# A change to a kernel

A Trainium2 kernel in Tile. Each change is traced through the code before it is run; then its result is given, and at the end why.

## The inputs

From the reference program:

~~~python
D_MODEL = 1024
BATCH = 1
SEQ = 512
DEPTH = 1
GRID_W = 64
CTX_LEN = 256
HEAD_DIM = 64
A_HEADS = 8
A_KV_HEADS = 2
A_GROUP = A_HEADS // A_KV_HEADS
A_WIDTH = A_HEADS * HEAD_DIM
B_HEADS = 4
B_V_DIM = 2 * HEAD_DIM
B_WIDTH = B_HEADS * B_V_DIM
N_BRANCH = 2
A_Q_COLS = A_HEADS * HEAD_DIM
A_KV_COLS = A_KV_HEADS * HEAD_DIM
B_QK_COLS = B_HEADS * 2 * HEAD_DIM
IN_SPLIT = [A_Q_COLS, A_KV_COLS, A_KV_COLS, B_QK_COLS, B_QK_COLS, B_WIDTH, D_MODEL, D_MODEL]
IN_COLS = sum(IN_SPLIT)
IN_OFFSETS = [int(v) for v in np.cumsum(IN_SPLIT)[:-1]]
ROPE_THETA = 10000.0
AXIS_PAIRS = HEAD_DIM // 4
Q_BLOCK = 128
N_EXPERTS = 32
TOP_K = 4
D_EXPERT = D_MODEL
SWIGLU_LIMIT = 7.0
SWIGLU_ALPHA = 1.702
MOE_BLOCK = 128
N_MOD = 6
EPS = 1e-6
SUBLN_EPS = 1e-5
kernel_name = "hybrid_gqa_diffattn_moe_dit_block"
~~~

The reference program's inputs, by name, type and shape:

~~~text
x: float32 [1, 512, 1024]
c: float32 [1, 1024]
ctx: float32 [1, 256, 1024]
c_ctx: float32 [1024]
w_ada: float32 [1, 1024, 6144]
b_ada: float32 [1, 6144]
norm_attn: float32 [1, 1024]
w_in: float32 [1, 1024, 4352]
q_norm_a: float32 [1, 64]
k_norm_a: float32 [1, 64]
q_norm_b: float32 [1, 64]
k_norm_b: float32 [1, 64]
lambda_q1: float32 [1, 64]
lambda_k1: float32 [1, 64]
lambda_q2: float32 [1, 64]
lambda_k2: float32 [1, 64]
subln_b: float32 [1, 128]
w_oa: float32 [1, 512, 1024]
w_ob: float32 [1, 512, 1024]
w_out: float32 [1, 1024, 1024]
norm_mlp: float32 [1, 1024]
router_w: float32 [1, 1024, 32]
router_b: float32 [1, 32]
w_gate: float32 [1, 32, 1024, 1024]
b_gate: float32 [1, 32, 1024]
w_up: float32 [1, 32, 1024, 1024]
b_up: float32 [1, 32, 1024]
w_down: float32 [1, 32, 1024, 1024]
b_down: float32 [1, 32, 1024]
~~~

## The kernel

This version passes the check below. Parts that the changes do not touch are left out, as marked.

~~~python
import math
from contextlib import ExitStack
import concourse.bass as bass
import concourse.tile as tile
from concourse import mybir
from concourse._compat import with_exitstack
FT = mybir.dt.float32
FR = mybir.dt.float32r
BF = mybir.dt.bfloat16
I32 = mybir.dt.int32
AF = mybir.ActivationFunctionType
OP = mybir.AluOpType
AX = mybir.AxisListType.X
PSUM = bass.MemoryType.PSUM
DRAM = bass.MemoryType.DRAM
T, TC, D, E = 512, 256, 1024, 32
NK = D // 128
# ... lines 18 to 22 left out
FIXED, SMALL, SLOTS = 1, 16, 64
# ... lines 24 to 30 left out
):
    nc = tc.nc
    PE, ACT, DVE, POOL, SP = nc.tensor, nc.scalar, nc.vector, nc.gpsimd, nc.sync
# ... lines 34 to 38 left out
    const = ctx.enter_context(tc.tile_pool(name="const", bufs=1))
    def open_pool(name, side=None, space=None, stack=None):
        s = stack if stack is not None else ctx
# ... lines 42 to 47 left out
    def mm(o, l, r, start, stop):
        PE.matmul(o, l, r, start=start, stop=stop)
    def rep(ap, n):
        return ap[:, None, :].to_broadcast([ap.shape[0], n, ap.shape[1]])
    def col(ap, n):
        return ap[:, :, None].to_broadcast([ap.shape[0], ap.shape[1], n])
    marks = const.tile([128, 2, 128], FT, name="marks")
    SP.dma_start(marks, marks_in.rearrange("p (a q) -> p a q", a=2))
    ident = marks[:, 0]
    identr = const.tile([128, 128], FR, name="identr")
    DVE.tensor_copy(identr, ident)
    before = const.tile([128, 128], BF, name="before")
    DVE.tensor_copy(before, marks[:, 1])
    ones_b = const.tile([128, 128], BF, name="ones_b")
    DVE.memset(ones_b, 1.0)
# ... lines 63 to 65 left out
    POOL.iota(iota_e, pattern=[[1, E]], base=0, channel_multiplier=0, allow_small_or_imprecise_dtypes=True)
    slots1 = const.tile([128, 128], FT, name="slots1")
    POOL.iota(slots1, pattern=[[1, 128]], base=1, channel_multiplier=0, allow_small_or_imprecise_dtypes=True)
    slots2 = const.tile([128, 128], FT, name="slots2")
    POOL.iota(slots2, pattern=[[0, 2], [1, 64]], base=1, channel_multiplier=0, allow_small_or_imprecise_dtypes=True)
# ... lines 71 to 73 left out
    aux = const.tile([128, 2, 4, E], FT, name="aux")
    rkm = const.tile([128, 4, E], FT, name="rkm")
    cap = const.tile([128, E], FT, name="cap")
    def tokens_of(a):
        POOL.iota(a[:, 0], pattern=[[128, 4], [0, E]], base=-T, channel_multiplier=1,
                  allow_small_or_imprecise_dtypes=True)
    tokens_of(aux)
# ... lines 81 to 85 left out
    gv = open_pool("gv", "left", stack=gst)
    wst = ExitStack()
    wp = open_pool("wp", "left", stack=wst)
    acc2 = gv.tile([128, 2, D], FT, name="acc")
    acc = [acc2[:, j] for j in range(2)]
    gm_bc = gv.tile([128, D], FT, name="gm")
    right = ExitStack()
    base = open_pool("base", "right", stack=right)
    gA = [base.tile([128, 4, T], FT, name=f"g{j}") for j in range(2)]
    yA = base.tile([128, 4, T], FT, name="y")
    rsq = base.tile([128, 4, 16], FT, name="rsq")
    gsub = base.tile([128, 1], FT, name="gsub")
    nlam = base.tile([128, 1], FT, name="nlam")
    cp = open_pool("cp", "right", stack=right)
    cTH = cp.tile([128, NK, TC], FR, name="cH")
    cTL = cp.tile([128, NK, TC], FR, name="cL")
    hst = ExitStack()
    hp = open_pool("hp", "right", stack=hst)
    hTH = hp.tile([128, NK, T], FR, name="hTH")
# ... lines 105 to 113 left out
    def widen(stack):
        wide.append(open_pool("wp2", "left", stack=stack))
# ... lines 116 to 122 left out
    def load_raw(ap, a, b):
        raw = block("wraw", a, b, FT, 2)
        SP.dma_start(raw, ap)
        return raw
    def split_w(raw, sub=None, at=None):
        a, b = raw.shape[1], raw.shape[2]
        if at is None:
            h, l = block("wh", a, b, FR, 3), block("wl", a, b, FR, 3)
        else:
            h, l = at[:, 0], at[:, 1]
        ACT.copy(h, raw)
        (sub or DVE).tensor_sub(l, raw, h)
# ... lines 135 to 137 left out
    def rsqrt(pool, v, y, n, bufs=2):
        t = pool.tile([128, n], FT, name=f"rs_t{n}", bufs=bufs)
        DVE.tensor_scalar(y.bitcast(I32), v.bitcast(I32), 1, None, op0=OP.logical_shift_right)
# ... lines 141 to 148 left out
    ps = open_pool("ps0", space=PSUM, stack=pst)
# ... lines 150 to 154 left out
    PE.transpose(p_cols[:, :41], cr, ident[:41, :41])
# ... lines 156 to 161 left out
    DVE.tensor_scalar(s2, s2, 0.5, 0.5, op0=OP.mult, op1=OP.add)
# ... lines 163 to 167 left out
    DVE.reduce_sum(fold, ident.rearrange("p (j m) -> p m j", m=32)[:, 0:2], axis=AX)
    ms = sp.tile([128, 8], FT, name="ms")
    rr = sp.tile([128, 8], FT, name="rr")
    def normalized(src, nt, o, junk):
        v, r = ms[:, o:o + nt], rr[:, o:o + nt]
        for i in range(nt):
            ACT.activation(junk, src[:, i], AF.Square, scale=1.0 / 32.0, accum_out=v[:, i:i + 1])
        DVE.tensor_scalar(v, v, EPS, None, op0=OP.add)
        rsqrt(sp, v, r, nt)
        for i in range(nt):
            DVE.tensor_scalar(src[:, i], src[:, i], r[:, i:i + 1], None, op0=OP.mult)
    def channels(ps, src, nt, k, dst, bufs):
        p = ps.tile([128, 4, 128], FT, name="ptr", bufs=bufs)
        for i in range(nt):
            PE.transpose(p[:, i], src[:, i, k * 128:(k + 1) * 128], ident)
        ACT.copy(dst, p[:, :nt].rearrange("p i t -> p (i t)"))
    def tables():
        chans = sp.tile([128, 8, HD], FT, name="h32", bufs=2)
        SP.dma_start(chans, chans_in.to_broadcast([128, 8 * HD]).rearrange("p (j d) -> p j d", d=HD))
# ... lines 187 to 193 left out
        DVE.reduce_sum(le, lp, axis=AX)
        ACT.activation(le, le, AF.Exp)
        DVE.tensor_sub(nlam, le[:, 1:2], le[:, 0:1])
        DVE.tensor_scalar(nlam, nlam, LAM_INIT, None, op0=OP.subtract)
        for j in range(4):
            POOL.tensor_mul(rope[j][:, 0], rt[:, 0], rep(gains[:, j], 4))
            g2 = gains[:, j].rearrange("p (d two) -> p d two", two=2)
            s4 = rt[:, 1].rearrange("p i (d two) -> p i d two", two=2)
            o2 = rope[j][:, 1].rearrange("p i (d two) -> p i d two", two=2)
            for a in range(2):
                POOL.tensor_mul(o2[:, :, :, a], s4[:, :, :, a], rep(g2[:, :, 1 - a], 4))
# ... lines 205 to 207 left out
    def columns(hf):
        for n in (2 * hf, 2 * hf + 1):
            row = xin[:, n % 2, 0:512] if hf else hraw[6 + n]
            (ACT.copy if n % 2 else DVE.tensor_copy)(row, p_mod[:, n])
            for j in range(4 * n, 4 * n + 4):
                mm(p_mc[:, j], row[:, (j % 4) * 128:(j % 4 + 1) * 128], fold, True, True)
        js = slice(8 * hf, 8 * hf + 8)
        DVE.tensor_add(md[:, js], p_mc[:, js], col(cols[:, 24 + 8 * hf:32 + 8 * hf], 2))
    for hf in range(2):
        raws = []
        for k in range(NK):
            w = w_ada[k * 128:(k + 1) * 128, hf * D:(hf + 1) * D].rearrange("p (o d) -> p o d", o=1)
            if k % 2 == 0:
                raw = sp.tile([128, 1, D], FT, name="araw", bufs=4)
                SP.dma_start(raw, w)
            else:
                raw = load_raw(w, 1, D)
            raws.append(raw)
            if k % 2:
                for n in range(2):
                    for b in (k - 1, k):
                        rows_ = slice(32 * (b % 4), 32 * (b % 4) + 32)
                        PE.matmul(p_mod[rows_, 2 * hf + n], sil32[:, b], raws[b][:, 0, n * 512:(n + 1) * 512],
                                  start=b < 4, stop=b >= 4, skip_group_check=True)
# ... lines 232 to 254 left out
    def modulated(raw, k, w, H, L):
        n = raw.shape[1]
        h = sp.tile([128, 512], FT, name="h32", bufs=2)
        ACT.activation(H, raw, AF.Identity, bias=Bc[:, k, w:w + 1], scale=Ac[:, k, w:w + 1])
        POOL.tensor_scalar(h[:, :n], raw, Ac[:, k, w:w + 1], Bc[:, k, w:w + 1], op0=OP.mult, op1=OP.add)
        DVE.tensor_sub(L(), h[:, :n], H)
    hTL = []
    def low(k):
        hTL.append(hp.tile([128, T], FR, name=f"l{k}"))
# ... lines 264 to 268 left out
    def product3(p, h, l, wh, wl, first, last):
        mm(p, h, wh, first, False)
        mm(p, h, wl, False, False)
        mm(p, l, wh, False, last)
    def product3g(p, wh, wl, h, l, first, last):
        mm(p, wh, h, first, False)
        mm(p, wl, h, False, False)
        mm(p, wh, l, False, last)
    late = []
    def flush(n=0):
        while len(late) > n:
# ... lines 280 to 288 left out
    def project(ps, ws, width, tiles, done, each, lag=1, then=None):
        out = None
        for i in tiles:
# ... lines 292 to 295 left out
            late.append(done(i, p))
# ... lines 297 to 299 left out
    def qk_post(pp, p, nh, j, i, is_q, bufs=2):
        n = nh * HD
        src = p[:, :n]
        sq = pp.tile([128, 512], FT, name="sq", bufs=bufs)
        ACT.activation(sq[:, :n], src, AF.Square, scale=0.125)
        v = pp.tile([128, nh], FT, name=f"v{nh}", bufs=2)
        DVE.reduce_sum(v, sq[:, :n].rearrange("p (h d) -> p h d", d=HD), axis=AX)
        DVE.tensor_scalar(v, v, EPS, None, op0=OP.add)
        r = pp.tile([128, nh], FT, name=f"y{nh}", bufs=2)
        rsqrt(pp, v, r, nh)
        s3 = src.rearrange("p (h d) -> p h d", d=HD)
# ... lines 311 to 322 left out
        S = rope[j][:, 1, i].rearrange("p (d two) -> p d two", two=2)
# ... lines 324 to 328 left out
    def split2(dst, src, sub):
        ACT.copy(dst[:, :, 0], src)
        sub.tensor_sub(dst[:, :, 1], src, dst[:, :, 0])
    def heads_transposed(ps, src, dst, i):
        for hh in range(2):
            pt = ps.tile([128, 4, 128], FR, name="ptr", bufs=2)
            for h in range(4):
                PE.transpose(pt[:, h], src[:, 4 * hh + h].rearrange("p a d -> p (a d)"), identr)
            ACT.copy(dst[:, 4 * hh:4 * hh + 4, i * 128:(i + 1) * 128], pt)
    pj = ExitStack()
    ps = open_pool("psA", space=PSUM, stack=pj)
    p_kva, pks = [], []
    for _ in range(3):
        pk = ps.tile([128, 2, 256], FT, name="pk", bufs=3)
        mm(pk.rearrange("p i c -> p (i c)"), before[:, 0:1].to_broadcast([128, 128]),
           ones_b[:, 0:1].to_broadcast([128, 512]), True, False)
        p_kva += [pk[:, 0], pk[:, 1]]
        pks.append(pk)
    w_kva = []
    for kc in range(4):
        w_kva.append(split_w(raw_kva[kc], at=sp.tile([128, 2, 2, 256], FR, name="araw", bufs=4)))
# ... lines 350 to 365 left out
    QTA = [base.tile([128, 4, T], FR, name=f"g{2 + j}") for j in range(2)]
    KHA = ap_.tile([128, 2, T + TC], FR, name="KHA")
    KLA = ap_.tile([128, 2, T + TC], FR, name="KLA")
    VAs = ap_.tile([128, 6, 2, 128], FR, name="VAs")
    pp = open_pool("pp", "right", stack=pj)
    def qa_done(i, p):
        o = qk_post(pp, p, 8, 0, i, True)
        q2 = pp.tile([128, 8, 2, HD], FR, name="q2", bufs=2)
        split2(q2, o, DVE)
        def pe():
            for hh in range(2):
                pt = ps.tile([128, 4, 128], FR, name="ptr", bufs=2)
                for h in range(4):
                    PE.transpose(pt[:, h], q2[:, 4 * hh + h].rearrange("p a d -> p (a d)"), identr)
                ACT.copy(QTA[hh][:, :, i * 128:(i + 1) * 128], pt)
        return pe
    def kva_done(t):
# ... lines 383 to 385 left out
        sq = pp.tile([128, 2, 2, HD], FT, name="sq", bufs=2, padded_shape=[128, 2, 4, HD])
# ... lines 387 to 390 left out
        DVE.reduce_sum(v, sq, axis=AX)
        v = v.rearrange("p i h -> p (i h)")
        DVE.tensor_scalar(v, v, EPS, None, op0=OP.add)
        r = pp.tile([128, 2, 2], FT, name="y4", bufs=2)
        rsqrt(pp, v, r.rearrange("p i h -> p (i h)"), 4)
        o = pp.tile([128, 2, 2, HD], FT, name="qr", bufs=2, padded_shape=[128, 2, 4, HD])
        DVE.tensor_mul(o, s4, r[:, :, :, None].to_broadcast([128, 2, 2, HD]))
        if t == 2:
            DVE.tensor_mul(o, o, gains[:, None, 1:2].to_broadcast([128, 2, 2, HD]))
        else:
            halves = [a.rearrange("p i h (d two) -> p i h d two", two=2) for a in (sq, o)]
            S = rope[1][:, 1, i:i + 2].rearrange("p i (d two) -> p i d two", two=2)
            for a in range(2):
                DVE.tensor_mul(halves[0][:, :, :, :, a], halves[1][:, :, :, :, 1 - a],
                               S[:, :, None, :, a].to_broadcast([128, 2, 2, HD // 2]))
            DVE.tensor_mul(o, o, rope[1][:, 0, i:i + 2, None, :].to_broadcast([128, 2, 2, HD]))
            DVE.tensor_add(o, o, sq)
        k2s = []
        for b in range(2):
            o4 = o[:, b, :, None, :].to_broadcast([128, 2, 2, HD])
            k2 = pp.tile([128, 2, 2, 2, HD], FR, name="k2", bufs=4)
            ACT.copy(k2[:, 0], o4)
            POOL.tensor_sub(k2[:, 1], o4, k2[:, 0])
            k2s.append(k2)
        def pe(b):
            pt = ps.tile([128, 2, 2, 128], FR, name="ptr", bufs=2)
            for hl in range(2):
                for h in range(2):
                    PE.transpose(pt[:, hl, h], k2s[b][:, hl, h].rearrange("p a d -> p (a d)"), identr)
            ts = slice((i + b) * 128, (i + b + 1) * 128)
            ACT.copy(KHA[:, :, ts], pt[:, 0])
            ACT.copy(KLA[:, :, ts], pt[:, 1])
# ... lines 423 to 425 left out
    for i in range(4):
# ... lines 427 to 431 left out
        late.append(qa_done(i, p))
# ... lines 433 to 451 left out
    fill = gates(lambda m: ps.tile([128, T], FT, name="pp", bufs=3) if m <= 1 else ps.tile([128, T], FT, name="pg", bufs=1),
# ... lines 453 to 458 left out
    ps = open_pool("psB", space=PSUM, stack=at)
    def scores(ps, tp, q_of, kh, kl, rs, P, sm):
        S = ps.tile([128, 768], FT, name="S", bufs=2, padded_shape=[128, 1024])
        for n0, n1 in ((0, 512), (512, 768)):
            mm(S[:, n0:n1], q_of[0], kh[:, n0:n1], True, False)
            mm(S[:, n0:n1], q_of[1], kl[:, n0:n1], False, True)
        mx = tp.tile([128, 1], FT, name="mx", bufs=4)
        DVE.reduce_max(mx, S, axis=AX)
# ... lines 467 to 469 left out
    def p_transposed(ps, Ps, kp):
        pt = ps.tile([128, 2, 256], FT, name="pt", bufs=2)
        for a in range(2):
            for qi in range(2):
                kt = 2 * kp + a
                PE.transpose(pt[:, a, qi * 128:(qi + 1) * 128], Ps[qi][:, kt * 128:(kt + 1) * 128], ident)
        return pt
    class UnitA:
        def __init__(self, qp, h):
            self.qp, self.h, self.kv, self.P, self.t = qp, h, h // 4, [], []
        def scores(self, qi):
            i, h = self.qp * 2 + qi, self.h
            P = tp.tile([128, 768], FT, name="P", bufs=6)
# ... lines 483 to 488 left out
            self.P.append(P)
        def transpose(self, kp):
            pt = p_transposed(ps, self.P, kp)
            H = tp.tile([128, 2, 256], FR, name="ptH", bufs=3)
            L = tp.tile([128, 2, 256], FR, name="ptL", bufs=3)
            ACT.copy(H, pt)
            DVE.tensor_sub(L, pt, H)
            self.t.append((H, L))
        def values(self, kp):
            if kp == 0:
                self.yp = ps.tile([128, 256], FT, name="yp", bufs=1, padded_shape=[128, 512])
            H, L = self.t[kp]
            for a in range(2):
                kt = 2 * kp + a
                mm(self.yp, VAs[:, kt, self.kv], H[:, a], kt == 0, False)
                mm(self.yp, VAs[:, kt, self.kv], L[:, a], False, kt == 5)
# ... lines 505 to 511 left out
    for n_unit, u in enumerate([UnitA(qp, h) for qp in range(2) for h in range(8)] + [None]):
# ... lines 513 to 540 left out
    KTB = bp.tile([128, 8, T + TC], FR, name="KTB")
# ... lines 542 to 545 left out
    ps = open_pool("psD", space=PSUM, stack=pj)
    def kb_done(i, p):
        o = qk_post(pp, p, 8, 3, i, False)
        k2 = pp.tile([128, 8, 2, HD], FR, name="q2", bufs=2)
# ... lines 550 to 561 left out
    def ada_rest(a, j, k):
        raw = load_raw(w_ada[k * 128:(k + 1) * 128, (2 + j) * D:(3 + j) * D].rearrange("p (o d) -> p o d", o=1), 1, D)
        DVE.scalar_tensor_tensor(a, raw[:, 0], sil[:, k, 0:1], a, op0=OP.mult, op1=OP.add)
    def ada_end(p, a, scale):
        for n in range(2):
            ns = slice(n * 512, (n + 1) * 512)
            mm(p[:, ns], ones_f, a[:, ns], True, True)
            ACT.activation(a[:, ns], p[:, ns], AF.Copy, scale=scale)
    ada_begin(acc[0], 0)
    ada_begin(acc[1], 1)
    ada_begin(gm_bc, 3)
    ada_todo = [(a, j, k) for k in range(NK) for a, j in ((acc[0], 0), (acc[1], 1), (gm_bc, 3))]
# ... lines 574 to 578 left out
    QBt = cp.tile([128, 4, 512], FT, name="cH")
# ... lines 580 to 582 left out
    gB = [base.tile([128, 4, T], FT, name=f"g{2 + j}") for j in range(2)]
    fill = gates(lambda m: ps.tile([128, T], FT, name="pg", bufs=1) if m > 1 else ps.tile([128, T], FT, name="pp", bufs=6),
# ... lines 585 to 606 left out
    ps = open_pool("psE", space=PSUM, stack=pe_)
# ... lines 608 to 610 left out
    yB = cp.tile([128, 4, T], FT, name="cL")
    def queries(u):
        h, i0 = u.h, 2 * u.qp
        q4 = QBt[:, i0:i0 + 2, h * 128:(h + 1) * 128].rearrange("p i (m d) -> p m i d", m=2)
        qds = [tp.tile([128, 2, 2, 2, HD], FR, name=f"qd{hl}", bufs=1) for hl in range(2)]
        for m in range(2):
            q_dup = q4[:, m, :, None, :].to_broadcast([128, 2, 2, HD])
            ACT.copy(qds[0][:, m], q_dup)
            POOL.tensor_sub(qds[1][:, m], q_dup, qds[0][:, m])
        def pe():
            u.q = []
            for hl in range(2):
                QT = tp.tile([128, 2, 256], FR, name=f"qt{hl}", bufs=2)
                pq = ps.tile([128, 4, 128], FR, name="pt", bufs=2)
                for j in range(4):
                    PE.transpose(pq[:, j], qds[hl][:, j // 2, j % 2].rearrange("p a d -> p (a d)"), identr)
                ACT.copy(QT.rearrange("p m t -> p (m t)"), pq.rearrange("p i t -> p (i t)"))
                u.q.append(QT)
        return pe
    class UnitB:
        def __init__(self, h, qp):
            self.h, self.qp, self.P, self.t, self.pm = h, qp, [], [], []
        def scores(self, qi, m):
            i, h = self.qp * 2 + qi, self.h
            P = tp.tile([128, 768], FT, name="P", bufs=4)
# ... lines 636 to 643 left out
            self.pm.append(P)
            if m:
# ... lines 646 to 649 left out
                self.P.append(self.pm[0])
        def transpose(self, kp):
            pt = p_transposed(ps, self.P, kp)
            F = tp.tile([128, 2, 256], FT, name="ptF", bufs=2)
            ACT.copy(F, pt)
            self.t.append(F)
        def values(self, kp):
            for a in range(2):
                kt = 2 * kp + a
                mm(yp, VBt[:, kt, self.h * 128:(self.h + 1) * 128], self.t[kp][:, a], kt == 0, kt == 5)
        def end(self):
# ... lines 661 to 664 left out
            def pe():
                for qi in range(2):
                    i = qp * 2 + qi
                    mm(pv[:, 4 * h + i:4 * h + i + 1], sq[:, qi * 128:(qi + 1) * 128], ones_f[:, 0:1], True, True)
                if qp:
                    subln(h)
            late.append(pe)
    def subln(h):
# ... lines 673 to 678 left out
        def pe():
            p = ps.tile([128, T], FT, name="pt", bufs=2)
            for i in range(4):
                mm(p[:, i * 128:(i + 1) * 128], t[:, i:i + 1].to_broadcast([128, 128]), ident, True, True)
            DVE.scalar_tensor_tensor(yB[:, h], yB[:, h], gsub, p, op0=OP.mult, op1=OP.mult)
        late.append(pe)
    def merge_a(m, p):
        g = gA[m // 4][:, m % 4]
        DVE.scalar_tensor_tensor(g, g, 1.0, p, op0=OP.add, op1=OP.mult)
    yst = ExitStack()
    opened = {}
    def halves(name, src, sub):
        H, L = (opened["yp"].tile([128, 4, T], FR, name=name + c) for c in "HL")
        for k in range(4):
            ACT.copy(H[:, k], src[:, k])
            sub.tensor_sub(L[:, k], src[:, k], H[:, k])
        return H, L
    def filler(gate):
        yield from gate
# ... lines 698 to 700 left out
        acc.append(ac.tile([128, D], FT, name="ac"))
        ada_begin(acc[2], 2)
        yield from out_products(lambda m: ps.tile([128, T], FT, name="pg", bufs=1), w_oa, *halves("yA", yA, DVE),
# ... lines 704 to 708 left out
    for j, u in enumerate(units + [None]):
# ... lines 710 to 744 left out
    for k in range(NK):
        ada_rest(acc[2], 2, k)
# ... lines 747 to 750 left out
    for a, scale in ((acc[0], 0.5), (acc[1], 1.0)):
        ada_end(ps.tile([128, D], FT, name="S", bufs=2), a, scale)
    mTH, mTL = [], []
    def merge_b(m, p):
        a, b = gA[m // 4][:, m % 4], gB[m // 4][:, m % 4]
        DVE.scalar_tensor_tensor(b, b, 1.0, p, op0=OP.add, op1=OP.mult)
        DVE.tensor_add(b, b, a)
        if m % 4 == 3:
            j = m // 4
            h = base.tile([128, 4, T], FR, name=f"g{j}")
            l = base.tile([128, 4, T], FR, name="g2") if j else cp.tile([128, 4, T], FR, name="cH")
            for k in range(4):
                ACT.copy(h[:, k], gB[j][:, k])
                DVE.tensor_sub(l[:, k], gB[j][:, k], h[:, k])
            mTH.append(h)
            mTL.append(l)
    for _ in out_products(lambda m: ps.tile([128, 768], FT, name="S", bufs=2, padded_shape=[128, 1024])[:, :T],
                          w_ob, yBH, yBL, merge_b, DVE):
        pass
    yst.close()
    pe_.close()
    ex, f1 = ExitStack(), ExitStack()
    rp = open_pool("rp", "right", stack=right)
    fp = open_pool("fp", "right", stack=f1)
    ps = open_pool("psM", space=PSUM, stack=ex)
    braw = fp.tile([96, D], FT, name="hT", bufs=2)
    for j, b in enumerate((b_gate, b_up, b_down)):
        POOL.dma_start(braw[32 * j:32 * j + 32], b[0])
    x1s = [rp.tile([128, 2, D], FT, name=f"x1{j}") for j in range(2)]
    x1 = [x1s[i // 2][:, i % 2] for i in range(4)]
# ... lines 781 to 787 stand in the diff
    rb = fp.tile([128, E], FT, name="rb")
    POOL.dma_start(rb, router_b.to_broadcast([128, E]))
    bias = rp.tile([128, 2, D], FR, name="bias")
    DVE.memset(bias[64:128, 1].bitcast(FT), 0.0)
    sel = rp.tile([128, 2, E], FR, name="sel")
    DVE.memset(sel.bitcast(FT), 0.0)
    for j in range(0, 128, 32):
        DVE.tensor_copy(sel[j:j + 32, j // 64], identr[j:j + 32, j:j + 32])
    auxs = rp.tile([128, 4, E, 4], FR, name="auxs")
    DVE.memset(auxs.bitcast(FT), 0.0)
    DVE.tensor_copy(auxs[:, :, :, 0], aux[:, 0])
    rkms = rp.tile([128, 4, E], FT, name="rkms")
    perm = rp.tile([128, E], I32, name="perm")
    ties = rp.tile([128, E], FT, name="ties")
    POOL.iota(ties, pattern=[[-1, E]], base=E - 1, channel_multiplier=0, allow_small_or_imprecise_dtypes=True)
    for e in range(FIXED):
        POOL.memset(ties[:, e:e + 1], -1e5 * (e + 1))
    groups = rp.tile([128, 4], FT, name="groups")
    POOL.memset(groups, 0.0)
    for g in range(4):
        POOL.memset(groups[32 * g:32 * g + 32, g:g + 1], 1.0)
    diag = rp.tile([128, E], FT, name="diag")
    for g in range(4):
        DVE.tensor_copy(diag[32 * g:32 * g + 32], marks[32 * g:32 * g + 32, 0, 32 * g:32 * g + 32])
    xg = []
    for b, n in enumerate((D, 512)):
        t = rp.tile([128, n], FT, name=f"xg{b}")
        POOL.memset(t, 0.0)
        xg.append(t)
# ... lines 817 to 819 left out
            DVE.tensor_scalar(b, b, 1.0, None, op0=OP.add)
        o = 64 * (j % 2)
        ACT.copy(bias[o:o + 32, j // 2], b)
        DVE.tensor_sub(bias[o + 32:o + 64, j // 2], b, bias[o:o + 32, j // 2])
    rws = fp.tile([128, NK, E], FT, name="rws")
    mods = fp.tile([128, 2, NK], FT, name="mods")
    h2s, hTs = {}, {}
    def router_weights():
        pc = ps.tile([128, D], FT, name="py", bufs=1)[:, 0:2 * NK].rearrange("p (a k) -> p a k", a=2)
        for a, v in enumerate((sc_bc, sh_bc)):
            for k in range(NK):
                PE.transpose(pc[:, a, k:k + 1], v[0:1, k * 128:(k + 1) * 128], ident[:1, :1])
        DVE.tensor_copy(mods, pc)
        pb = ps.tile([128, D], FT, name="py", bufs=1)[:, 512:512 + E]
        for k in range(NK):
            mm(pb, mods[:, 1, k:k + 1].to_broadcast([128, 128]), rw[:, k], k == 0, k == NK - 1)
        DVE.tensor_add(rb, rb, pb)
        DVE.tensor_mul(rws, rw, col(mods[:, 0], E))
    def channels_x1(i, n):
        if n == 0:
            hTs[i] = fp.tile([128, NK, 128], FT, name="hT", bufs=2)
        pt = ps.tile([128, NK, 128], FT, name="pt", bufs=1)
        for k in range(4 * n, 4 * n + 4):
            PE.transpose(pt[:, k], x1[i][:, k * 128:(k + 1) * 128], ident)
# ... lines 844 to 850 stand in the diff
        xi, h2, hT = x1[i], h2s[i], hTs[i]
        ms = fp.tile([128, 1], FT, name="ms2", bufs=2)
        r = fp.tile([128, 1], FT, name="r1", bufs=2)
        DVE.scalar_tensor_tensor(ms, sqs[:, i, 0:1], EPS, sqs[:, i, 1:2], op0=OP.add, op1=OP.add)
        rsqrt(fp, ms, r, 1)
        DVE.scalar_tensor_tensor(h2, h2, r, sh_bc, op0=OP.mult, op1=OP.add)
        (ACT if i == 3 else POOL).dma_start(h2d[i * 128:(i + 1) * 128], h2)
        POOL.dma_start(out2[i * 128:(i + 1) * 128], xi)
        lg = fp.tile([128, E], FT, name="lg", bufs=2)
        mk = fp.tile([128, E], FT, name="mk", bufs=2)
        m8 = fp.tile([128, 8], FT, name="m8", bufs=2)
        def transposes():
            channels_x1(i, 1)
        def logits():
            py = ps.tile([128, D], FT, name="py", bufs=1)
            pl = py[:, 0:E]
            for k in range(NK):
                mm(pl, hT[:, k], rws[:, k], k == 0, k == NK - 1)
            DVE.scalar_tensor_tensor(lg, pl, r, rb, op0=OP.mult, op1=OP.add)
            DVE.max(m8, lg)
            gt = fp.tile([128, E], FT, name="gt", bufs=2)
            eq = fp.tile([128, E], FT, name="eq", bufs=2)
            need = fp.tile([128, 1], FT, name="need", bufs=2)
            DVE.tensor_scalar(gt, lg, m8[:, 3:4], None, op0=OP.is_gt)
            DVE.tensor_scalar(eq, lg, m8[:, 3:4], None, op0=OP.is_equal)
            DVE.reduce_sum(need, gt, axis=AX)
            DVE.tensor_scalar(need, need, -1.0, 4.0, op0=OP.mult, op1=OP.add)
            sc = fp.tile([128, E], FT, name="scn", bufs=2)
# ... lines 879 to 882 left out
            masks.append(mkb)
            DVE.tensor_add(mk, gt, eq)
        def ranks():
            pr = ps.tile([128, D], FT, name="py", bufs=1)[:, 512:512 + E]
            mm(pr, before, masks[i], True, i == 0)
            for j in range(i):
                mm(pr, ones_b, masks[j], False, j == i - 1)
            nv = fp.tile([128, 1], FT, name="nv", bufs=2)
            DVE.tensor_scalar(nv, m8[:, 0:1], -1.0, None, op0=OP.mult)
            ex = fp.tile([128, E], FT, name="ex", bufs=2)
            ACT.activation(ex, lg, AF.Exp, bias=nv)
            DVE.tensor_mul(ex, ex, mk)
            sm = fp.tile([128, 1], FT, name="sme", bufs=2)
            DVE.reduce_sum(sm, ex, axis=AX)
            DVE.reciprocal(sm, sm)
            DVE.tensor_scalar(aux[:, 1, i], ex, sm, None, op0=OP.mult)
            DVE.scalar_tensor_tensor(rkm[:, i], pr, 1.0, mk, op0=OP.add, op1=OP.mult)
# ... lines 900 to 905 left out
    sqs = fp.tile([128, 4, 2], FT, name="sqs")
    ws = out_group(0)
    for n in range(2):
        ns = slice(n * 512, (n + 1) * 512)
        for i in range(4):
            p = ps.tile([128, D], FT, name=("pg", "pu")[i % 2], bufs=1)[:, ns]
# ... lines 912 to 922 left out
            if n == 0 and i == 0:
                ada_end(ps.tile([128, D], FT, name="py", bufs=1), acc[2], 1.0)
                DVE.scalar_tensor_tensor(sc_bc, sc_bc, 1.0, nm, op0=OP.add, op1=OP.mult)
            if n == 0 and i == 3:
                ws = out_group(1)
            t = fp.tile([128, 512], FT, name="xt", bufs=2)
            DVE.tensor_mul(t, p, ga_bc[:, ns])
            DVE.tensor_add(x1[i][:, ns], x1[i][:, ns], t)
            ACT.activation(t, x1[i][:, ns], AF.Square, scale=1.0 / 32.0, accum_out=sqs[:, i, n:n + 1])
            if n:
                scaled(i, 1)
                stages.append(routed(i))
                if i:
                    stages[i - 1][1]()
            else:
                if i:
                    expert_bias(i - 1)
                if i == 2:
                    router_weights()
    wst.close()
    xp = open_pool("xp", "left", stack=ex)
    LARGE = E - FIXED - SMALL
    seq = []
    for j in range(E // 2):
        seq += [(j - 1 if j else None, False), (LARGE + j, True)]
    mats = [(w, e) for e in range(2) for w in (w_gate, w_up, w_down)]
    mats += [(w, e + a) for e in range(2, E, 2) for w in (w_gate, w_up, w_down) for a in range(2)]
# ... lines 950 to 957 stand in the diff
    def weights_of(w, e, cs):
        rows = slice(cs * 256, (cs + 1) * 256)
        if e < FIXED:
            return w[e, rows].rearrange("(p a) f -> p a f", p=128)
        if e not in number:
            r = seq[e][0]
            number[e] = nc.values_load(perm[0:1, r:r + 1], engines=[mybir.EngineType.SP], min_val=0, max_val=E - 1,
                                       skip_runtime_bounds_check_because="a permutation of the experts' numbers")
        return w[bass.ds(number[e], 1), rows].rearrange("o (p a) f -> p (o a) f", p=128)
    def fetch(n=len(order)):
        while free and at_block[0] < n:
            i = at_block[0]
            at_block[0] += 1
            place_of_block[i] = free.pop(0)
            pool, tag = places[place_of_block[i]]
            raws[i] = pool.tile([128, 2, D], FT, name=tag)
            (POOL if 8 <= i < 12 else SP).dma_start(raws[i], weights_of(*order[i]))
    def used_up(i):
        free.append(place_of_block[i])
        if i >= len(places) or at_block[0] >= len(places):
            fetch()
    def ahead(n=BEFORE):
        while len(split) < n and at_split[0] < len(to_split):
            i, a = to_split[at_split[0]]
            if i not in raws:
                return
            wh = xp.tile([128, D], FR, name="wh", bufs=BEFORE + 1)
            ACT.copy(wh, raws[i][:, a])
            wl = xp.tile([128, D], FR, name="wl", bufs=BEFORE)
            DVE.tensor_sub(wl, raws[i][:, a], wh)
            split[i, a] = wh, wl
# ... lines 989 to 1004 stand in the diff
        r, small = seq[e]
        pi = ps.tile([128, NK, 128], FT, name="pt", bufs=1)[:, 0, 0:4]
# ... lines 1007 to 1013 stand in the diff
            DVE.tensor_scalar(ix, pi[:, 0:1], float(T), None, op0=OP.add)
        if e:
            DVE.reduce_sum(w, pi[:, 1:3], axis=AX)
        else:
            DVE.tensor_copy(w, pi[:, 1:2])
        place[e] = ix, w
    def by_place(t, small):
        return t.rearrange("t (n d) -> (t n) d", n=2) if small else t
    def gathered(e):
        small = seq[e][1]
        POOL.indirect_dma_start(
# ... lines 1025 to 1033 stand in the diff
    for j in range(4):
        mm(counts, ones_b, masks[j], j == 0, j == 3)
    key = fp.tile([128, E], FT, name="key")
    DVE.scalar_tensor_tensor(key, counts, float(E), ties, op0=OP.mult, op1=OP.add)
    DVE.tensor_copy(cap, counts)
    tmp = fp.tile([128, E], FT, name="tmp")
    own = fp.tile([128, 1], FT, name="own")
    DVE.tensor_mul(tmp, key, diag)
    DVE.reduce_sum(own, tmp, axis=AX)
    less = xp.tile([128, E], BF, name="less")
    DVE.tensor_scalar(less, key, own, None, op0=OP.is_lt)
    DVE.tensor_scalar(tmp, key, own, None, op0=OP.is_gt)
    rank = fp.tile([128, 1], FT, name="rank")
    DVE.reduce_sum(rank, tmp, axis=AX)
    blocks = xp.tile([128, 4, E], FT, name="blocks")
    halvesr = xp.tile([128, 2, E], FR, name="halvesr")
    at = fp.tile([128, E], FT, name="at")
# ... lines 1051 to 1075 stand in the diff
    gm2 = ep.tile([128, 512], FT, name="gm2")
    spread = [ep.tile([128, 2, 3, SLOTS], FR, name=f"spread{j}") for j in range(2)]
    for n in range(2):
        POOL.tensor_copy(gm2[64 * n:64 * n + 64], gm_bc[64 * n:64 * n + 64, n * 512:(n + 1) * 512])
        POOL.memset(spread[n].bitcast(FT), 0.0)
    parts_by = [1, 1, 2, 2, 2, 2, 3, 4]
    def product(p, X, w, e, hooks):
        small = seq[e][1]
        for k in range(NK):
            if k in hooks:
                hooks[k]()
            i, a = block_of[id(w), e, k // 2], k % 2
            if small:
                for n in range(2):
                    PE.matmul(p[64 * n:64 * n + 64], X[:, k], raws[i][:, a, n * 512:(n + 1) * 512], start=False, stop=True,
                              skip_group_check=True)
                if a:
                    used_up(i)
                ahead(parts_by[k])
            else:
                ahead(1)
                wh, wl = split.pop((i, a))
                for lhs, rhs in ((X[0], wh), (X[1], wh), (X[0], wl)):
                    for n in range(2):
# ... lines 1100 to 1109 stand in the diff
            X = ep.tile([128, NK, SLOTS], FT, name=name + "S")
            ACT.copy(X.rearrange("p (n c) t -> p n c t", n=2), pt[:, 0:4].rearrange("p c (n t) -> p n c t", n=2))
# ... lines 1112 to 1125 stand in the diff
            if j != 1:
                both[0] = ps.tile([128, 2, 512], FT, name="py", bufs=1)
            p = both[0][:, j % 2]
            s = spread[(e // 2) % 2]
            if j == 0:
                POOL.tensor_copy(s[:, :, 1], halvesr[:, :, r:r + 1].to_broadcast([128, 2, SLOTS]))
            for n in range(2):
                rows = s[:, u].rearrange("p g c -> p (g c)")[:, 64 - 64 * n:192 - 64 * n]
                mm(p, rows, bias[:, j // 2, n * 512:(n + 1) * 512], n == 0, n == 1)
            return p
        p = ps.tile([128, D], FT, name=("pg", "pu")[results[0] % 2], bufs=1)
        results[0] += 1
        rows = (halvesr[:, u, r:r + 1] if e else sel[:, u, 0:1]).to_broadcast([128, 128])
        for n in range(2):
            ns = slice(n * 512, (n + 1) * 512)
            mm(p[:, ns], rows, bias[:, j // 2, ns], True, False)
        return p
    X, G, A = {}, {}, {}
    def name_of(e):
        return "gS" if seq[e][1] else "gL"
    def gate(e, hooks={}):
        p = result(e, 0)
        product(p, X[e], w_gate, e, hooks)
        G[e] = ep.tile([128, p.shape[1]], FT, name=name_of(e))
        ACT.activation(G[e], p, AF.Gelu_apprx_sigmoid)
    def up(e, hooks={}):
        p = result(e, 1)
        product(p, X[e], w_up, e, hooks)
        DVE.tensor_scalar(p, p, LIMIT + 1.0, 1.0 - LIMIT, op0=OP.min, op1=OP.max)
        DVE.scalar_tensor_tensor(G[e], G[e], G_MAX, p, op0=OP.min, op1=OP.mult)
    def down(e, hooks={}):
        p = result(e, 2)
        product(p, A[e], w_down, e, hooks)
        small = seq[e][1]
        y = ep.tile([128, p.shape[1]], FT, name=name_of(e))
        DVE.scalar_tensor_tensor(y, p, place[e][1], gm2 if small else gm_bc, op0=OP.mult, op1=OP.mult)
        POOL.indirect_dma_start(
            out=by_place(out2, small), out_offset=bass.IndirectOffsetOnAxis(ap=place[e][0][:, 0:1], axis=0),
# ... lines 1164 to 1170 stand in the diff
    def hot(e):
        if e < E:
            ohs[e] = one_hot(e)
    def place_of(e):
        if e < E:
            placed(e, ohs.pop(e))
            gathered(e)
    def places_counted():
        pr = ps.tile([128, NK, 128], FT, name="pt", bufs=1)[:, 0, 0:E]
        mm(pr, ones_b, less, True, True)
        few, over = (ep.tile([128, E], FT, name=n) for n in ("few", "over"))
        DVE.tensor_scalar(few, pr, 4.0 * LARGE - 0.5, None, op0=OP.is_gt)
        DVE.tensor_scalar(over, pr, 4.0 * (E - FIXED) - 0.5, None, op0=OP.is_lt)
        DVE.tensor_mul(few, few, over)
        DVE.tensor_scalar(few, few, float(SLOTS - 128), 128.0, op0=OP.mult, op1=OP.add)
        DVE.tensor_sub(over, cap, few)
        DVE.tensor_copy(cap, few)
        cm = ep.tile([128, 1], FT, name="cm")
        DVE.reduce_max(cm, over, axis=AX)
        DVE.tensor_scalar(cm, cm, 0.0, None, op0=OP.max)
# ... lines 1191 to 1197 stand in the diff
        down(0, {1: lambda: input_of(2), 4: lambda: act_of(1)})
        down(1, {3: lambda: input_of(3)})
        for l in range(2, E, 2):
            gate(l, {0: lambda: hot(l + 2), 3: lambda: place_of(l + 2), 4: lambda: hot(l + 3), 7: lambda: place_of(l + 3)})
            gate(l + 1)
            up(l)
            up(l + 1, {5: lambda: act_of(l)})
            down(l, {1: lambda: input_of(l + 2), 5: lambda: act_of(l + 1)})
            down(l + 1, {3: lambda: input_of(l + 3)})
    ex.close()
    right.close()
    count = nc.values_load(cmax[0:1, 0:1], min_val=0, max_val=T)
    with tc.If(count > 0):
        vs = ExitStack()
        vp = open_pool("vp", stack=vs)
        ps = open_pool("psI", space=PSUM, stack=vs)
        xT = vp.tile([128, NK, T], FT, name="xT")
        acc = vp.tile([128, 4, D], FT, name="accv")
        POOL.memset(acc, 0.0)
        Wov = vp.tile([128, 4, E], FT, name="Wov")
        DVE.tensor_tensor(Wov, rkm, rep(cap, 4), op=OP.is_gt)
        DVE.tensor_mul(Wov, Wov, aux[:, 1])
        now = vp.tile([128, 1], FT, name="now")
        DVE.memset(now, 0.0)
        for i in range(4):
# ... lines 1223 to 1225 left out
            for k in range(NK):
                PE.transpose(p[:, k], t[:, k * 128:(k + 1) * 128], ident)
            ACT.copy(xT[:, :, i * 128:(i + 1) * 128], p)
        with tc.For_i(0, E, 1) as e:
# ... lines 1230 to 1235 left out
            for j, b in enumerate((b_gate, b_up, b_down)):
                SP.dma_start(gb[:, j], b[0][bass.ds(e, 1)].to_broadcast([128, D]))
            m = vp.tile([128, E], FT, name="vm")
            DVE.tensor_scalar(m, iota_e, now, None, op0=OP.is_equal)
            DVE.tensor_scalar(now, now, 1.0, None, op0=OP.add)
            for i in range(4):
# ... lines 1242 to 1246 left out
                for j, wt in enumerate((gw, uw)):
                    p = ps.tile([128, D], FT, name=f"vp{j}")
                    for n in range(2):
                        ns = slice(n * 512, (n + 1) * 512)
                        for k in range(NK):
                            mm(p[:, ns], xT[:, k, i * 128:(i + 1) * 128], wt[:, k, ns], k == 0, k == NK - 1)
                    t = vp.tile([128, D], FT, name=f"vg{j}")
                    DVE.tensor_add(t, p, gb[:, j])
                    gu.append(t)
# ... lines 1256 to 1263 left out
                for k in range(NK):
                    PE.transpose(p[:, k], u[:, k * 128:(k + 1) * 128], ident)
# ... lines 1266 to 1268 left out
                for n in range(2):
                    ns = slice(n * 512, (n + 1) * 512)
                    for k in range(NK):
                        mm(p[:, ns], aT[:, k], dw[:, k, ns], k == 0, k == NK - 1)
                DVE.tensor_add(u, p, gb[:, 2])
                DVE.scalar_tensor_tensor(acc[:, i], u, wc, acc[:, i], op0=OP.mult, op1=OP.add)
        for i in range(4):
            DVE.tensor_mul(acc[:, i], acc[:, i], gm_bc)
            POOL.dma_start(out2[i * 128:(i + 1) * 128], acc[:, i], accum_op=OP.add)
# ... lines 1278 to 1293 left out
def kernel(**inputs):
# ... lines 1295 to 1311 left out
    for name, a in feed:
        arrays[f"in_{name}_dram"] = a
        args.append(nc.dram_tensor(f"in_{name}_dram", a.shape, _mybir.dt.from_np(a.dtype), kind="ExternalInput").ap())
    for i, (shape, dtype) in enumerate(_OUTS):
        dt = _mybir.dt.from_np(_np.dtype(dtype))
        args.append(nc.dram_tensor(f"out_{i}_dram", shape, dt, kind="ExternalOutput").ap())
# ... lines 1318 to 1320 left out
    got = tuple(r.results[0][f"out_{i}_dram"] for i in range(len(_OUTS)))
    return got[0]
~~~

## The check

Each version is built for the chip and then run in the instruction-level simulator with its race detector on. The run must end, and the outputs must be finite and agree with the reference within bounds. A version can fail by a data race, a semaphore race, a deadlock, NaN or inf, wrong values, a read of memory that it has not written, or a refusal by the build. The simulator fills memory that was never written with NaN and refuses most reads of bytes that still belong to an earlier tile. Tile gives a tile its slot at its first write; tiles of one tag take their slots in the order in which the code first writes them, while other ready work may be reordered; a deadlock over slots is found when the kernel is built. The race detector takes semaphore waits and drains, with what follows from them, as order. Queue order serves between TensorE's matmuls and transposes, except in the row-tile case below; on another engine it does not order a compute instruction's write after an earlier compute instruction's read, whatever the distance. It also counts as data races, when nothing orders them, two engines on one PSUM bank and 32-partition quadrant, reads included; two matmuls from different row tiles of one tiling mode into one bank and quadrant; and two Pool instructions in which different Q7 cores both read or both write the same 16 partitions, the cores being counted from each operand's start partition. A wait on an engine's compute instruction covers its earlier compute instructions. Most reads of SBUF or PSUM bytes last written under another tensor's name are refused, padding included.

## Change 1, to the kernel above

~~~diff
--- before.py
+++ after.py
@@ -781,7 +781,7 @@
     for i in range(4):
         POOL.dma_start(x1[i], x2[i * 128:(i + 1) * 128])
     ga_bc, sh_bc, sc_bc = acc
-    nm = fp.tile([128, D], FT, name="h2", bufs=2)
+    nm = fp.tile([128, D], FT, name="h2", bufs=3)
     POOL.dma_start(nm, norm_mlp.to_broadcast([128, D]))
     rw = fp.tile([128, NK, E], FT, name="rw")
     POOL.dma_start(rw, router_w[0].rearrange("(k p) e -> p k e", p=128))
@@ -844,7 +844,7 @@
         ACT.copy(hTs[i][:, 4 * n:4 * n + 4], pt[:, 4 * n:4 * n + 4])
     def scaled(i, n):
         if n == 0:
-            h2s[i] = fp.tile([128, D], FT, name="h2", bufs=2)
+            h2s[i] = rp.tile([128, 2, D], FT, name="raw2")[:, 0] if i == 3 else fp.tile([128, D], FT, name="h2", bufs=3)
         ns = slice(n * 512, (n + 1) * 512)
         (DVE if i == 3 and n else POOL).tensor_mul(h2s[i][:, ns], x1[i][:, ns], sc_bc[:, ns])
     def routed(i):
@@ -950,8 +950,8 @@
     order = [(w, e, cs) for w, e in mats for cs in range(4)]
     to_split = [(i, a) for i, (w, e, cs) in enumerate(order) if not seq[e][1] for a in range(2)]
     block_of = {(id(w), e, cs): i for i, (w, e, cs) in enumerate(order)}
-    places = [(rp, f"raw{j}") for j in range(3)] + [(base, "y"), (cp, "cL"), (base, "g3"), (base, "g0"), (base, "g1"),
-              (cp, "cH"), (base, "g2"), (rp, "x10"), (gv, "acc"), (rp, "x11")]
+    places = [(rp, "raw0"), (rp, "raw1"), (base, "y"), (cp, "cL"), (base, "g3"), (base, "g0"), (base, "g1"), (cp, "cH"),
+              (base, "g2"), (rp, "x10"), (gv, "acc"), (rp, "x11"), (rp, "raw2")]
     number, raws, split = {}, {}, {}
     at_block, at_split, BEFORE = [0], [0], 4
     free, place_of_block = list(range(len(places))), {}
@@ -989,16 +989,32 @@
             at_split[0] += 1
             if a:
                 used_up(i)
+    def every_other(src, k):
+        return src[:, k // 2 * 256:k // 2 * 256 + 256].rearrange("p (c a) -> p a c", a=2)[:, k % 2]
     place = {}
+    x0 = ps.tile([128, D], FT, name="pg", bufs=1)
+    for n in range(2):
+        mm(x0[:, n * 512:(n + 1) * 512], before[:, 0:1].to_broadcast([128, 128]),
+           ones_b[:, 0:1].to_broadcast([128, 512]), True, False)
+    oh0 = []
+    def first_input(i):
+        oh0.append(xp.tile([128, 128], FT, name=f"oh{i}"))
+        DVE.tensor_scalar(oh0[i], slots1, rkm[:, i, 0:1], None, op0=OP.is_equal)
+        for k in range(NK):
+            PE.matmul(x0[:, k * 128:(k + 1) * 128], every_other(h2s[i], k), oh0[i], start=False, stop=i == 3,
+                      skip_group_check=True)
     with tc.high_priority(300):
         stages[3][0]()
         stages[2][2]()
+        for i in range(3):
+            first_input(i)
         stages[3][1]()
         stages[3][2]()
+        first_input(3)
     def one_hot(e):
-        oh = xp.tile([128, 4, 128], FR if e else FT, name="oh", bufs=1)
+        oh = xp.tile([128, 4, 128], FR, name="oh", bufs=1)
         r, small = seq[e]
-        of = (rkms[:, :, r:r + 1] if e else rkm[:, :, 0:1]).to_broadcast([128, 4, 128])
+        of = rkms[:, :, r:r + 1].to_broadcast([128, 4, 128])
         DVE.tensor_tensor(oh, rep(slots2 if small else slots1, 4), of, op=OP.is_equal)
         return oh
     def placed(e, oh):
@@ -1007,7 +1023,7 @@
         ix = xp.tile([128, 1], I32, name="ix", bufs=6)
         w = xp.tile([128, 1], FT, name="wsl", bufs=6)
         for i in range(4):
-            mm(pi if e else pi[:, 0:2], oh[:, i], auxs[:, i, r] if e else aux[:, :, i, 0], i == 0, i == 3)
+            mm(pi if e else pi[:, 0:2], oh[:, i] if e else oh0[i], auxs[:, i, r] if e else aux[:, :, i, 0], i == 0, i == 3)
         if small:
             DVE.scalar_tensor_tensor(ix, pi[:, 0:1], 2.0, none, op0=OP.mult, op1=OP.add)
         else:
@@ -1025,9 +1041,7 @@
             out=xg[e % 2], out_offset=None, in_=by_place(h2d, small),
             in_offset=bass.IndirectOffsetOnAxis(ap=place[e][0][:, 0:1], axis=0),
             bounds_check=(2 * T if small else T) - 1, oob_is_err=False)
-    ada_end(ps.tile([128, D], FT, name="pg", bufs=1), gm_bc, 1.0)
-    placed(0, one_hot(0))
-    gathered(0)
+    ada_end(ps.tile([128, NK, 128], FT, name="pt", bufs=1).rearrange("p k t -> p (k t)"), gm_bc, 1.0)
     fetch(2)
     srt = ps.tile([128, D], FT, name="py", bufs=1)
     counts = srt[:, 0:E]
@@ -1051,25 +1065,27 @@
     DVE.tensor_scalar(at, iota_e, rank, None, op0=OP.is_equal)
     for g in range(4):
         DVE.tensor_scalar(blocks[:, g], at, groups[:, g:g + 1], None, op0=OP.mult)
-    ecol = fp.tile([128, 1], FT, name="ecol")
+    ecol = xp.tile([128, 1], FT, name="ecol")
     DVE.tensor_mul(tmp, iota_e, diag)
     DVE.reduce_sum(ecol, tmp, axis=AX)
-    mm(srt[:, 32:32 + E], ecol.to_broadcast([128, 128]), blocks[:, 0], True, True)
-    DVE.tensor_copy(perm, srt[:, 32:32 + E])
-    for a, t in enumerate((rkm, aux[:, 1])):
-        PE.transpose(srt[:, 512 + 128 * a:640 + 128 * a], t.rearrange("p i e -> p (i e)"), ident)
-    bye = fp.tile([128, 2, 128], FT, name="bye")
-    DVE.tensor_copy(bye, srt[:, 512:768].rearrange("p (a t) -> p a t", a=2))
-    for a in range(2):
-        mm(srt[:, 768 + 128 * a:896 + 128 * a], bye[:, a], blocks.rearrange("p g e -> p (g e)"), True, True)
     for u in range(2):
         POOL.tensor_add(halvesr[:, u], blocks[:, 2 * u], blocks[:, 2 * u + 1])
-    with tc.manual_schedule(engines={mybir.EngineType.Activation, mybir.EngineType.DVE}):
+    bye = xp.tile([128, 2, 128], FT, name="oh", bufs=1, padded_shape=[128, 4, 128])
+    def sorted_first():
+        mm(srt[:, 32:32 + E], ecol.to_broadcast([128, 128]), blocks[:, 0], True, True)
+        DVE.tensor_copy(perm, srt[:, 32:32 + E])
+        for a, t in enumerate((rkm, aux[:, 1])):
+            PE.transpose(srt[:, 512 + 128 * a:640 + 128 * a], t.rearrange("p i e -> p (i e)"), ident)
+        DVE.tensor_copy(bye, srt[:, 512:768].rearrange("p (a t) -> p a t", a=2))
+    def sorted_then():
+        for a in range(2):
+            mm(srt[:, 768 + 128 * a:896 + 128 * a], bye[:, a], blocks.rearrange("p g e -> p (g e)"), True, True)
         DVE.tensor_copy(rkms, srt[:, 768:896].rearrange("p (i e) -> p i e", i=4))
         weights = srt[:, 896:1024].rearrange("p (i e) -> p i e", i=4)
         DVE.tensor_copy(auxs[:, :, :, 1], weights)
         DVE.tensor_sub(auxs[:, :, :, 2], weights, auxs[:, :, :, 1])
-        ahead(3)
+    with tc.manual_schedule(engines={mybir.EngineType.Activation, mybir.EngineType.DVE}):
+        ahead(2)
     f1.close()
     ep = open_pool("ep", "right", stack=ex)
     fetch()
@@ -1100,10 +1116,11 @@
                         ns = slice(n * 512, (n + 1) * 512)
                         mm(p[:, ns], lhs[:, k], rhs[:, ns], False, k == NK - 1 and rhs is wl)
                 ahead(BEFORE if e == 0 and w is w_gate else min(BEFORE, NK - 1 - k))
-    def every_other(src, k):
-        return src[:, k // 2 * 256:k // 2 * 256 + 256].rearrange("p (c a) -> p a c", a=2)[:, k % 2]
     def transposed(src, small, name):
-        pt = ps.tile([128, NK, 128], FT, name="pt", bufs=1)
+        if src is None:
+            pt = x0.rearrange("p (k t) -> p k t", k=NK)
+        else:
+            pt = ps.tile([128, NK, 128], FT, name="pt", bufs=1)
         if small:
             for k in range(4):
                 PE.transpose(pt[:, k], every_other(src, k), ident)
@@ -1112,14 +1129,14 @@
             return X
         H = ep.tile([128, NK, 128], FR, name=name + "H")
         L = ep.tile([128, NK, 128], FR, name=name + "L")
-        for k in range(NK):
+        for k in range(NK if src is not None else 0):
             PE.transpose(pt[:, k], every_other(src, k), ident)
         for n in range(2):
             ks = slice(4 * n, 4 * n + 4)
             ACT.copy(H[:, ks], pt[:, ks])
             DVE.tensor_sub(L[:, ks], pt[:, ks], H[:, ks])
         return H, L
-    results, both = [0], [None]
+    results, both = [1], [None]
     def result(e, j):
         u, (r, small) = j % 2, seq[e]
         if small:
@@ -1164,7 +1181,7 @@
             in_=y, in_offset=None, bounds_check=(2 * T if small else T) - 1, oob_is_err=False, compute_op=OP.add)
     def input_of(e):
         if e < E:
-            X[e] = transposed(xg[e % 2], seq[e][1], "x")
+            X[e] = transposed(xg[e % 2] if e else None, seq[e][1], "x")
     def act_of(e):
         A[e] = transposed(G[e], seq[e][1], "a")
     ohs = {}
@@ -1191,7 +1208,7 @@
         DVE.tensor_copy(cmax, cm)
     with tc.manual_schedule(engines={mybir.EngineType.PE, mybir.EngineType.Activation, mybir.EngineType.DVE}):
         input_of(0)
-        gate(0, {1: lambda: hot(1), 4: lambda: place_of(1)})
+        gate(0, {1: sorted_first, 2: lambda: placed(0, None), 3: sorted_then, 4: lambda: hot(1), 6: lambda: place_of(1)})
         up(0, {2: lambda: hot(2), 3: lambda: input_of(1), 5: lambda: place_of(2)})
         gate(1, {1: lambda: hot(3), 3: lambda: place_of(3), 5: lambda: act_of(0)})
         up(1, {4: places_counted})
~~~

### Trace

**Step 1. The diff in order.**
- `nm` and `h2s[0..2]`: tag `h2` in `fp` goes from 2 to 3 slots of 4096 B. `h2s[3]` becomes half of `raw2` (rp, 8192 B).
- `places`: still 13, with `raw2` moved to the end.
- `every_other` moves up. `x0` is a new `pg` PSUM tile (2 banks), seeded by two matmuls. `first_input` makes `oh0` to `oh3` in `xp` and 8 matmuls each.
- `one_hot` loses its expert 0 case, and `placed` takes `oh0[i]`.
- `gm_bc`'s `ada_end` moves to `pt`. `placed(0)` and `gathered(0)` leave that point.
- `ecol` and `bye` go to `xp`, `bye` under tag `oh`. The writes of `perm`, `bye`, `rkms` and `auxs` move into `sorted_first` and `sorted_then`. `ahead(3)` becomes `ahead(2)`.
- `transposed(None)` reads `x0`, and `results` starts at 1.
- `gate(0)` gets hooks 1, 2, 3, 4 and 6.

**Step 2. Tag `h2`.** The first writes run `nm`, `h2s[0]`, `h2s[1]`, `h2s[2]`. With 3 slots, `h2s[2]` waits for `nm`. The last read of `nm` is `DVE.scalar_tensor_tensor(sc_bc, sc_bc, 1.0, nm, ...)` at n = 0, i = 0, which waits on no `h2s`. `h2s[0]` to `h2s[2]` then stay until `first_input`, and no later tile asks for that tag. The slots close without a cycle.

**Step 3. `x0`.** Does `start=False` add to something defined? The seed is `before[:, 0:1]` against ones, with `start=True` over columns 0:512 and 512:1024. That is one whole bank each, over 128 partitions. The Trainium skill's PSUM page says such a matmul clears a bank's bits and then sets them on the columns it writes. Column 0 of a strict "before" mask is zero; the passing `pks` seed uses the same operand for its accumulation, though the mask's data are not printed. Each block k then gets four additions, i = 0..3.

The lhsT is `every_other(h2s[i], k)`, 128 tokens by 128 channels in steps of 2. The rhs is 128 tokens by 128 slots, so the output is channels by slots. That is what transposing the gathered rows gave. Empty slots are zero, as the memset `xg` gave. Both operands are FT in SBUF, which TensorE may read.

**Step 4. Order of the first inputs.** `first_input(2)` reads `rkm[:, 2, 0:1]`, which `ranks` writes through `stages[2][2]`, called just before. `first_input(3)` follows `stages[3][2]`. `h2s[3]` is finished by `h2 * r + sh_bc` in `routed(3)`, traced earlier in the output loop. Every read follows its write in the code.

**Step 5. PSUM tags.** `x0` follows the last `pg` tile of the output loop. `results = [1]` sends `gate(0)` to `pu` and `up(0)` to `pg`. `input_of(0)` comes before both in the code and reads `x0` completely. `srt` holds `py` through hook 3, and the next `py` tile is the one for `gate(1)`. `pt` serves `ada_end`, then `pi` at hook 2, then `pi` at hook 6. No tile in this chain waits on a later one.

**Step 6. Tag `oh`.** `bye` is 1024 B, padded to 2048 B, and its last readers are the matmuls in `sorted_then` at k = 3. `hot(1)` at k = 4 takes the slot next. `oh0` to `oh3` have tags of their own. `ecol` and `blocks` are in `xp`, so closing `f1` before hook 1 leaves them alive.

**Step 7. Space.** `fp` grows by 4096 B less `bye` and `ecol`; `xp` grows by 2048 B plus `ecol`. `wp`, `wp2` and the output groups are left out, so the total cannot be formed.

**Step 8. The moved write of `perm`.** The copy `DVE.tensor_copy(perm, srt[:, 32:32 + E])` is now traced at hook k = 1 of `gate(0)`. Does anyone read `perm` before that? The only printed reader is in `weights_of`: `nc.values_load(perm[0:1, r:r + 1], engines=[SP])`, taken for any e with `e >= FIXED`, that is e >= 1.

The fetches by hand:
- `fetch(2)`: `free` is 0..12. Blocks 0 and 1 go to places 0 and 1 and leave `free` = [2..12], `at_block` = 2. Both are e = 0, so `perm` is not read.
- `ahead(2)` splits (0, 0) and (0, 1). With a = 1, `used_up(0)` appends place 0. Since `at_block` = 2 < 13, no fetch follows. `free` = [2..12, 0], 12 entries.
- `fetch()` after `ep` opens has n = `len(order)` = 32·3·4 = 384, so only `free` limits it. It takes blocks 2 to 13.

**Step 9. Which experts are these?** `mats` starts with e = 0 over gate, up, down, then e = 1. With 4 blocks each, `order[0..11]` is expert 0, `order[12]` is `(w_gate, 1, 0)` and `order[13]` is `(w_gate, 1, 1)`. `seq[1]` = (LARGE + 0, True) = (15, True), since LARGE = 32 - 1 - 16 = 15. At i = 12, 1 is not in `number`, so `perm[0:1, 15:16]` is loaded into an SP register there.

This `fetch()` is traced before the manual schedule that calls `gate(0)`. In the old code the copy into `perm` stood before it. Could dependency tracking move the load after the new copy? Dependencies follow code order: the load has no earlier writer, and the later copy becomes a write after a read. Nothing makes the load wait for hook 1.

**Step 10. Another writer of `perm`?** The printed lines hold only `perm = rp.tile([128, E], I32, name="perm")` and the moved copy. No memset covers it, unlike `sel` and `auxs`. Lines 817 to 819, 879 to 882, 900 to 905 and 912 to 922 are left out, but they sit in the bias, mask, stage and output-loop code. The load therefore reads unwritten bytes of `perm`, and its value would steer the DMAs of blocks 12 and 13.

**Step 11. Remaining moves.** `rkms` and `auxs` are filled at k = 3, before `hot(1)` at 4 and `place_of(1)` at 6. `placed(0, None)` reads `aux` and `oh0`, both ready, and `down(0)` uses `place[0]` later. Only `perm` is out of order.

**Step 12. Weighing.** The `perm` read is certain on every schedule, because it is fixed by code order. It should appear as a read of memory never written. A builder that rejects a read of a tile without a slot would report it at build time instead, which is the lesser alternative. Wrong DMA addresses would come only after the read. The forecast is a failure on the unwritten read.

Verdict before the run: it reads memory that it has not written, or goes out of bounds (chance of passing: 5 in 100).

### Result

The version read memory that it had not written, or went out of bounds.

~~~text
RuntimeError: Attempt to read data for sbuf tensor perm_5027 (id: 870) accessed memory that's potentially conflicting with
  - yBH_4803 (line 691, id: 842)
~~~

## Why change 1 failed

Another version passed the same check. Against the failing version:

~~~diff
--- before.py
+++ after.py
@@ -954,6 +954,7 @@
               (base, "g2"), (rp, "x10"), (gv, "acc"), (rp, "x11"), (rp, "raw2")]
     number, raws, split = {}, {}, {}
     at_block, at_split, BEFORE = [0], [0], 4
+    known = [12]
     free, place_of_block = list(range(len(places))), {}
     def weights_of(w, e, cs):
         rows = slice(cs * 256, (cs + 1) * 256)
@@ -965,7 +966,7 @@
                                        skip_runtime_bounds_check_because="a permutation of the experts' numbers")
         return w[bass.ds(number[e], 1), rows].rearrange("o (p a) f -> p (o a) f", p=128)
     def fetch(n=len(order)):
-        while free and at_block[0] < n:
+        while free and at_block[0] < min(n, known[0]):
             i = at_block[0]
             at_block[0] += 1
             place_of_block[i] = free.pop(0)
@@ -995,13 +996,13 @@
     x0 = ps.tile([128, D], FT, name="pg", bufs=1)
     for n in range(2):
         mm(x0[:, n * 512:(n + 1) * 512], before[:, 0:1].to_broadcast([128, 128]),
-           ones_b[:, 0:1].to_broadcast([128, 512]), True, False)
+           ones_b[:, 0:1].to_broadcast([128, 512]), True, True)
     oh0 = []
     def first_input(i):
         oh0.append(xp.tile([128, 128], FT, name=f"oh{i}"))
         DVE.tensor_scalar(oh0[i], slots1, rkm[:, i, 0:1], None, op0=OP.is_equal)
         for k in range(NK):
-            PE.matmul(x0[:, k * 128:(k + 1) * 128], every_other(h2s[i], k), oh0[i], start=False, stop=i == 3,
+            PE.matmul(x0[:, k * 128:(k + 1) * 128], every_other(h2s[i], k), oh0[i], start=False, stop=True,
                       skip_group_check=True)
     with tc.high_priority(300):
         stages[3][0]()
@@ -1074,6 +1075,8 @@
     def sorted_first():
         mm(srt[:, 32:32 + E], ecol.to_broadcast([128, 128]), blocks[:, 0], True, True)
         DVE.tensor_copy(perm, srt[:, 32:32 + E])
+        known[0] = len(order)
+        fetch()
         for a, t in enumerate((rkm, aux[:, 1])):
             PE.transpose(srt[:, 512 + 128 * a:640 + 128 * a], t.rearrange("p i e -> p (i e)"), ident)
         DVE.tensor_copy(bye, srt[:, 512:768].rearrange("p (a t) -> p a t", a=2))
~~~

The diff moves `DVE.tensor_copy(perm, srt[:, 32:32 + E])` into `sorted_first`, which is hook 1 of `gate(0)`. The unlimited `fetch()` after `ep` opens still comes earlier in the code. By then `fetch(2)` has taken blocks 0 and 1, and `ahead(2)` has returned place 0, so 12 places are free and `fetch()` takes blocks 2 to 13. Block 12 is `(w_gate, 1, 0)`, so `weights_of` calls `nc.values_load(perm[0:1, 15:16])` with no earlier write of `perm`. The bytes were last written as `yBH`, which the message names. The deciding rule is the check's own: most reads of SBUF or PSUM bytes last written under another tensor's name are refused, this load of `perm` among them.

The repair cures this. `known = [12]` with `min(n, known[0])` stops at block 11, the last of expert 0. `sorted_first` raises the limit and calls `fetch()` only after the copy. Until then `used_up` starts no fetch, since `at_block[0]` is 12 and `len(places)` is 13. The passing version also sets `stop=True` on the seed and on every matmul into `x0`. The message concerns `perm` alone, so those two lines play no part in the reported fault, and the runs shown do not tell whether the check needs them.

A chip would be harmed too (not run). Stale `yBH` bits would become the expert number, with the runtime bounds check skipped, and `number[e]` would keep it for all of expert 1's blocks. The DMAs would read wrong weights or an invalid address, which the Trainium skill's page on hangs lists as a likely cause of an aborted DMA.

The trace in hindsight. Steps 8 and 9 decided it. Recounted, they hold: 12 free places, blocks 2 to 13, `order[12]` as expert 1's first block, and `seq[1]` = (15, True).

Step 12 is false in "It should appear as a read of memory never written": the message reports bytes still conflicting with `yBH`, an earlier tile's data. Step 10's "unwritten bytes" holds only for the name `perm`.

The result settles step 12's doubt about the builder: `perm` got an address and the simulator refused the read. It also supports step 10's reading that no left-out line writes `perm` first. Step 7 left the space total open, and the program did get built.

To carry over. When a write is moved into a later hook, look for readers behind prefetch helpers: count how far each fetch runs with the places free at that point, and check whether any block it reaches reads the moved value.
